# A change to a kernel

A Trainium2 kernel in raw Bass. Each change is traced through the code before it is run; then its result is given, and at the end why.

## The inputs

From the reference program:

~~~python
D_MODEL = 1024
BATCH = 1
SEQ = 256
DEPTH = 1
MIX_WIDTH = D_MODEL
MOBA_HEAD_DIM = 64
MOBA_WIDTH = MIX_WIDTH // 2
MOBA_HEADS = MOBA_WIDTH // MOBA_HEAD_DIM
MOBA_BLOCK = 256
MOBA_TOPK = 3
MOBA_Q_CHUNK = 64
GDN_HEAD_DIM = 128
GDN_WIDTH = MIX_WIDTH - MOBA_WIDTH
GDN_HEADS = GDN_WIDTH // GDN_HEAD_DIM
GDN_CONV = 4
GDN_CHUNK = 64
N_GROUPS = 4
EXPERTS_PER_GROUP = 8
EXPERT_TOPK = 2
EXPERT_FF = D_MODEL // 4
RMS_EPS = 1e-6
IN_SPLITS = (MOBA_WIDTH, MOBA_WIDTH, MOBA_WIDTH, 3 * GDN_WIDTH, GDN_WIDTH, GDN_HEADS, GDN_HEADS)
IN_PROJ_WIDTH = 3 * MOBA_WIDTH + 4 * GDN_WIDTH + 2 * GDN_HEADS
GRID_W = 64
CTX_LEN = 256
HEAD_DIM = 64
A_HEADS = 8
A_KV_HEADS = 2
A_WINDOW = 128
A_BLOCK = 128
B_HEADS = 8
NA_MAX_KH = 8
NA_KW = 16
NA_ROW_BLOCK = 2
A_WIDTH = A_HEADS * HEAD_DIM
A_KV_WIDTH = A_KV_HEADS * HEAD_DIM
B_WIDTH = B_HEADS * HEAD_DIM
MIX_WIDTH_2 = A_WIDTH + B_WIDTH
IN_COLS = A_WIDTH + 2 * A_KV_WIDTH + 3 * B_WIDTH
N_MOD = 6
ROPE_BASE = 10000.0
EPS = 1e-6
def setup_inputs(seed=0):
    out = dict(first_inputs(seed))
    for name, value in second_inputs(seed + 1).items():
        if name != "x":
            out[name + "_2"] = value
    return out
def setup_inputs(seed=0):
    import zlib
    import numpy as np
    out = dict(_drawn_inputs(seed))
    spreads = {}
    factors = {'gdn_norm': 3.549,
     'final_norm': 2.919,
     'b_mod_2': 3.455,
     'norm1_g_2': 6.725,
     'qn_a_2': 8.0,
     'kn_a_2': 8.0,
     'sink_a_2': 8.0,
     'qn_b_2': 8.0,
     'kn_b_2': 8.0,
     'rpb_b_2': 25.646,
     'on_a_2': 13.955,
     'on_b_2': 19.901,
     'norm2_g_2': 3.933}
    for name, (base, spread) in spreads.items():
        noise = np.random.default_rng([zlib.crc32(name.encode()), seed]).standard_normal(out[name].shape)
        drawn = base * np.exp(spread * noise) if base else spread * noise
        out[name] = __import__('jax').numpy.asarray(drawn.astype(out[name].dtype))
    for name, factor in factors.items():
        out[name] = (out[name] * factor).astype(out[name].dtype)
    return out
~~~

## The kernel

This version passes the check below. Parts that the changes do not touch are left out, as marked.

~~~python
from contextlib import ExitStack
import concourse.bass as bass
import numpy as np
from concourse import mybir
F32 = mybir.dt.float32
F32R = mybir.dt.float32r
I32 = mybir.dt.int32
ALU = mybir.AluOpType
ACT = mybir.ActivationFunctionType
AX = mybir.AxisListType.X
P = 128
T = 256
NB = T // P
D = 1024
KD = D // P
# ... lines 16 to 19 left out
GH, GD = 4, 128
# ... lines 21 to 26 left out
EPG = P // SLOTS
ROUNDS = T // SLOTS
PASSES = NE // EPG
GRID = 64
AH, BH, HD = 8, 8, 64
# ... lines 32 to 35 left out
SLOT = 2048
NS = 8
MU = 12
LEVELS = 7
OUTPUTS_AT, SINK_AT, DIVIDE_AT, SQUARES_AT, NORM_AT = 19, 20, 22, 24, 26
MOD_LEVELS, MOD_DELTA, MOD_MIXED = (0, 1, 2, 3, 4, 5, 6), (7, 8, 9), (10, 11)
def constants():
    cols, at = [], {}
# ... lines 44 to 46 left out
        at[name] = (sum(c.shape[1] for c in cols), a.shape[1])
# ... lines 48 to 86 left out
ROWS = {}
# ... lines 88 to 90 left out
    ROWS[_name] = _n
    _n += _k
N_ROWS = _n
def two_blocks(nc, consts, where, i, out):
    with ExitStack() as ctx:
        def sb(name, shape, dt=F32):
            return ctx.enter_context(nc.sbuf_tensor(name, shape, dt))
        def sem(name):
            return ctx.enter_context(nc.semaphore(name))
        C = sb("consts", [P, consts.shape[1]])
# ... lines 101 to 106 stand in the diff
        with ExitStack() as place:
            for name, first, shape in (("hidden_parts", 2048, [P, 2, 2, 512]), ("unit_parts0", 8192, [P, 2, SLOT]),
                                       ("unit_parts1", 13824, [P, 2, SLOT]), ("column_parts", 17920, [P, 2, KD, T]),
                                       ("unit_parts2", 22016, [P, 2, SLOT])):
                if first > end:
# ... lines 112 to 117 stand in the diff
        vc = sb("vec_cols", [P, N_ROWS])
        modT = sb("mod_cols", [P, 48, 2])
        modA = sb("mod_gains", [P, 3, KD])
        wr = sb("w_route", [P, KD, NR])
        qkn = sb("qk_gains", [P, 4, HD])
        head4 = sb("per_head4", [P, 2, 4])
        sink = sb("sinks", [P, AH])
        brow = sb("bmod_rows", [6 * KD, P])
        bcol = sb("bmod_cols", [P, 6 * KD])
        col = sb("small", [P, 512])
        def ar(a, *dims):
            n = int(np.prod(dims))
            v = arena[:, a:a + n]
            if len(dims) == 1:
# ... lines 132 to 138 stand in the diff
        g = ar(8192, GQKV, T)
        convin = ar(11264, GQKV, T + 3)
        bv, DU, PT = ar(11264, NB, GH, P), ar(12288, NB, GH, P), ar(13312, NB, GH, P)
        sq = ar(14372, 8, T)
        X, Y = ar(14372, NB, GH, P), ar(15396, NB, GH, P)
# ... lines 144 to 149 left out
        csil = ar(25380, KD, 32)
        rows = ar(25636, P)
# ... lines 152 to 177 left out
        bias = (ar(6144, BH, T), ar(2048, BH, T))
# ... lines 179 to 182 left out
        PSV = [ctx.enter_context(nc.psum_tensor(f"psv{n}", [P, 512], F32)) for n in range(3)]
        PSA = [ctx.enter_context(nc.psum_tensor(f"psa{n}", [P, 512], F32)) for n in range(3)]
        PSX = [ctx.enter_context(nc.psum_tensor(f"psx{n}", [P, 512], F32)) for n in range(2)]
# ... lines 186 to 191 stand in the diff
        s_pad0, s_pad1, s_pad2, s_bias_rows, bias_done = map(sem, ("s_pad0", "s_pad1", "s_pad2", "s_bias_rows", "bias_done"))
        v_ready, v_free, a_ready, a_free = map(sem, ("v_ready", "v_free", "a_ready", "a_free"))
        mod_ready, mod_copied = sem("mod_ready"), sem("mod_copied")
        power_req, power_done, dve_chain, act_chain = map(sem, ("power_req", "power_done", "dve_chain", "act_chain"))
        moe_unit_used, moe_onehots_picked = sem("moe_unit_used"), sem("moe_onehots_picked")
        unit_landed = [sem(f"unit_landed{n}") for n in range(NS)]
        expert_landed = [sem(f"expert_landed{n}") for n in range(MU)]
        unit2_landed = [sem(f"unit2_landed{n}") for n in range(NS)]
        squares_done, rows_normed, pad_done, silu_done, conv_done, qk_squares_done, qk_normed = map(
            sem, ("squares_done", "rows_normed", "pad_done", "silu_done", "conv_done", "qk_squares_done", "qk_normed"))
# ... lines 202 to 208 stand in the diff
            sem, ("route_exp_req", "route_exp_done", "chosen_done", "trips_ready"))
        moe_onehots_done, moe_tokens_ready, moe_tokens_copied, moe_scatter_ready, moe_scatter_copied, moe_gate_up_done, moe_silu_done, moe_hidden_done, moe_hidden_turned, moe_hidden_copied, moe_down_done, moe_down_copied, moe_sums_ready, moe_sums_added = map(
            sem, ("moe_onehots_done", "moe_tokens_ready", "moe_tokens_copied", "moe_scatter_ready", "moe_scatter_copied", "moe_gate_up_done", "moe_silu_done", "moe_hidden_done", "moe_hidden_turned", "moe_hidden_copied", "moe_down_done",
                  "moe_down_copied", "moe_sums_ready", "moe_sums_added"))
        scores2_done, exps2_done, turned2_done, probs2_copied, heads_squared = map(sem, ("scores2_done", "exps2_done", "turned2_done", "probs2_copied", "heads_squared"))
        upper_done, lower_done, columns_split = map(sem, ("upper_done", "lower_done", "columns_split"))
        qk2_normed, max2_done, sink_req, sink_exp_done, values2_done, values2_copied, heads_divided = map(
            sem, ("qk2_normed", "max2_done", "sink_req", "sink_exp_done", "values2_done", "values2_copied", "heads_divided"))
        mlp_gate_summed, mlp_up_summed = sem("mlp_gate_summed"), sem("mlp_up_summed")
        mlp_bank_ready, mlp_down_done, mlp_gate_done, mlp_hidden_done, mlp_sum_done, result_done, dbg = map(
            sem, ("mlp_bank_ready", "mlp_down_done", "mlp_gate_done", "mlp_hidden_done", "mlp_sum_done", "result_done", "dbg"))
# ... lines 220 to 222 left out
        gab = col[:, 8:24].rearrange("p (b n) -> p b n", b=NB)
        beta = col[:, 24:32].rearrange("p (b n) -> p b n", b=NB)
        gl = col[:, 32:40].rearrange("p (b n) -> p b n", b=NB)
# ... lines 226 to 230 left out
        gt = col[:, 76:100].rearrange("p (n b k) -> p n b k", n=3, b=NB)
        alog = col[:, 100:104]
# ... lines 233 to 245 left out
        def slot_of(n):
            return ring[:, n % NS, :]
        pre = []
        def unit512(lst, w, c0, ncols=512):
            kk = SLOT // ncols
            for k0 in range(0, KD, kk):
                lst.append((ncols, w[k0 * P:(k0 + kk) * P, c0:c0 + ncols].rearrange("(k p) n -> p k n", p=P)))
# ... lines 253 to 263 stand in the diff
            unit512(pre, w_out, n * 512)
        for n in MOD_MIXED:
            unit512(pre, w_mod, n * 512)
        w_in2 = i["w_in_2"].rearrange("l d n -> (l d) n")
        unit512(pre, w_in2, 512, 256)
# ... lines 269 to 281 left out
        def load_expert_unit(sp, n, e0):
            v = mview(n).rearrange("p (e n) -> p e n", e=EPG)
            if n < KD:
                up_half, pair = divmod(n, 4)
                src = (w_gate, w_up)[up_half][bass.ds(e0, EPG), :, :].rearrange("e (p k) f -> p e (k f)", k=KD)
                sp.dma_start(v, src[:, :, pair * 2 * FF:(pair + 1) * 2 * FF]).then_inc(expert_landed[n], 32)
            else:
                half, fc = divmod(n - KD, 2)
                src = w_down[bass.ds(e0, EPG), fc * P:(fc + 1) * P, half * 512:half * 512 + 512]
# ... lines 291 to 298 left out
        for c0 in (0, 1280, 768, 1792):
# ... lines 300 to 314 left out
        SB, TB = (PSA[0], PSA[1], PSA[2], PSV[2]), (PSV[0], PSV[1])
# ... lines 316 to 328 left out
        at = {}
        freed, freed2 = [], []
        @block.tensor
        def _(pe):
            def split_product(o, l, r, first, last):
                pe.matmul(o, l[0], r[0], start=first, stop=False)
                pe.matmul(o, l[1], r[0], start=False, stop=False)
                return pe.matmul(o, l[0], r[1], start=False, stop=last)
            nv = na = nu = 0
            def v_bank():
                nonlocal nv
                nv += 1
                if nv > 3:
                    pe.wait_ge(v_free, nv - 3)
                return PSV[(nv - 1) % 3]
            def a_bank():
                nonlocal na
                na += 1
                if na > 3:
                    pe.wait_ge(a_free, na - 3)
                return PSA[(na - 1) % 3]
            def unit(k=1):
                nonlocal nu
                got = []
                for _ in range(k):
                    pe.wait_ge(unit_landed[nu % NS], 16 * (nu // NS + 1))
                    ncols, src = pre[nu]
                    got.append(slot_view(nu, ncols, src))
                    nu += 1
                return got
            ident = c("ident")
# ... lines 360 to 379 left out
            pe.transpose(bank[:, 0:KD], rows[0:KD, :], ident[0:KD, 0:KD]).then_inc(v_ready, 1)
            keep_busy(6)
            pe.wait_ge(rows_normed, 1)
            turn(hn)
            pe.wait_ge(v_free, nv)
            pe.wait_ge(a_free, na)
            def cols_T(units):
                for pair in range(2):
                    bank = a_bank()
                    for cc in range(2):
                        for k in range(KD):
                            w = units[k // 4][:, k % 4, (2 * pair + cc) * P:(2 * pair + cc + 1) * P]
                            mm = pe.matmul(bank[:, cc * T:(cc + 1) * T], w, hT[:, k, :],
# ... lines 393 to 408 stand in the diff
                units = unit(2)
                bank = mod_bank(n)
                before = [m for m in range(n) if mod_bank(m) is bank]
                if before:
                    pe.wait_ge(mod_copied, before[-1] + 1)
                for r in range(2):
                    for j in range(4):
                        k = 4 * r + j
                        mm = pe.matmul(bank[32 * j:32 * j + 32, :], csil[:, k, :], units[r][:, j, :],
                                       start=(r == 0), stop=(r == 1))
                mm.then_inc(mod_ready, 1)
                freed.extend([(mod_ready, n + 1)] * 2)
            def mod_sums(n):
# ... lines 422 to 426 left out
                mm.then_inc(v_ready, 1)
                if n in (4, 5, 10, 11):
                    bank = v_bank()
                    pe.matmul(bank[:], c("sumrow"), mod_part(n), start=True, stop=True).then_inc(v_ready, 1)
                at["mod", n] = nv
            def mod_tiles(tiles):
                for m, n in enumerate(tiles):
                    mod_products(n)
# ... lines 435 to 457 stand in the diff
                mm = pe.matmul(bank[:, 4 * b:4 * b + 4], c("upto"), gl[:, b, :], start=True, stop=True)
            mm.then_inc(v_ready, 1)
            pe.wait_ge(decay_rows_done, 1)
            for b in range(NB):
# ... lines 462 to 471 stand in the diff
                bank = v_bank()
                for h in range(GH):
                    mm = pe.transpose(bank[:, h * P:(h + 1) * P], g[:, 8 + h, b * P:(b + 1) * P], ident)
                mm.then_inc(v_ready, 1)
# ... lines 476 to 478 left out
            mm.then_inc(v_ready, 1)
            for b in range(NB):
# ... lines 481 to 484 left out
                mm.then_inc(v_ready, 1)
                at["BT"] = nv
                bank = v_bank()
                for h in range(GH):
# ... lines 489 to 512 stand in the diff
                            mm = pe.matmul(bank[:, h * P:(h + 1) * P], Y[:, b, h, :], Wm[:, b, h, :],
                                           start=True, stop=True)
                        mm.then_inc(a_ready, 1)
                    bank = a_bank()
# ... lines 517 to 519 left out
                    mm.then_inc(a_ready, 1)
            def moba_scores(h):
                if h == 0:
                    pe.wait_ge(a_free, qk_at)
# ... lines 524 to 538 left out
            def moba_values(h, p_at):
                pe.wait_ge(v_free, p_at)
                q0 = MD * (h % 2)
                if h > 0 and h % 2 == 0:
                    pe.wait_ge(moba_values_copied, h // 2)
# ... lines 544 to 548 left out
                mm.then_inc(moba_values_done, 1)
            prev_p = None
            for n in range(LEVELS + 1):
                if n < LEVELS:
                    level_w(n)
                    w_at = nv
                moba_scores(n)
# ... lines 556 to 562 stand in the diff
                    mod_sums(MOD_LEVELS[n])
            moba_values(MH - 1, prev_p)
            pe.wait_ge(a_free, na)
            bank = v_bank()
            for h in range(GH):
                mm = pe.matmul(bank[:, h * P:(h + 1) * P], Y[:, 0, h, :], bv[:, 0, h, :], start=True, stop=True)
            mm.then_inc(v_ready, 1)
# ... lines 570 to 575 left out
            mm.then_inc(v_ready, 1)
# ... lines 577 to 750 left out
            def unit2(n):
                pe.wait_ge(unit2_landed[n % NS], 16 * (n // NS + 1))
                ncols, src = post[n]
# ... lines 754 to 797 left out
            def scores2(p):
                steps = []
                for n in (2 * p, 2 * p + 1):
# ... lines 801 to 804 left out
                    if kind == 0:
                        r0, ch, kch, qT, kT, kcT = HD * (h // 4), h % 4, 0, qaT, kaT, kcaT
                        plain, masked = (0, P) if b == 0 else (P, 0)
# ... lines 808 to 906 left out
            def hidden(w, bank, fc, t_0, t_1):
                for k in range(KD):
                    hi, lo = (w_[:, k, fc * P:(fc + 1) * P] for w_ in w)
# ... lines 910 to 959 left out
        def _(sp):
            for b in range(NB):
                sp.dma_start(xres[:, b, :], i["x"][0, b * P:(b + 1) * P, :]).then_inc(s_x[b], 16)
            v = lambda name: i[name]
            def stream(first, end):
                for n in range(first, end):
# ... lines 966 to 971 stand in the diff
                              ("norm2", v("norm2_g_2").rearrange("l (c p) -> (l c) p", p=P)),
                              ("on_a", v("on_a_2").rearrange("l (c p) -> (l c) p", p=P)),
                              ("on_b", v("on_b_2").rearrange("l (c p) -> (l c) p", p=P)),
                              ("conv", v("conv_w").rearrange("l i (c p) -> (l i c) p", p=P)),
# ... lines 976 to 980 left out
                sp.dma_start(rows[r0:r0 + src.shape[0], :], src).then_inc(s_gain if name == "attn" else s_rows, 16)
                if name == "attn":
                    stream(0, 2)
            sp.dma_start(brow[:], v("b_mod_2").rearrange("l (n c) -> (l n) c", c=P)).then_inc(s_rows, 16)
            stream(2, 4)
            sp.dma_start(C[:, FIRST:], i["consts"][:, FIRST:]).then_inc(s_const, 16)
            sp.dma_start(head4[:, 0, :], v("A_log").broadcast_to((P, 4))).then_inc(s_small, 16)
# ... lines 988 to 991 left out
            for which in range(2):
                c0 = (2 + 3 * which) * D
# ... lines 994 to 1035 left out
        def _(act):
            na = 0
            nch = 0
            def link(ins):
                nonlocal nch
                nch += 1
                ins.then_inc(act_chain, 1)
                act.wait_ge(act_chain, nch)
# ... lines 1044 to 1053 left out
            def turned(dst, scale=None, shift=None, pairs=(1, 3)):
                for kp in pairs:
                    bank = a_take()
                    for kk in range(2):
# ... lines 1058 to 1063 left out
                        else:
                            ins = act.activation(dst[:, k, :], b_, ACT.Identity, scale=scale[:, k:k + 1],
                                                 bias=shift[:, k:k + 1])
                    ins.then_inc(a_free, 1)
            for b in range(NB):
                act.wait_ge(s_x[b], 16)
# ... lines 1070 to 1080 stand in the diff
                act.activation(convin[:, 2 * n:2 * n + 2, 3:], bank[:].rearrange("p (c t) -> p c t", c=2),
                               ACT.Copy).then_inc(a_free, 1)
            def conv_silu(n):
                act.wait_ge(conv_done, n + 1)
                act.activation(g[:, 4 * n:4 * n + 4, :], g[:, 4 * n:4 * n + 4, :], ACT.Silu).then_inc(silu_done, 1)
            def conv_squares(n):
                act.wait_ge(silu_done, n + 1)
                act.activation(sq[:, 4 * n:4 * n + 4, :], g[:, 4 * n:4 * n + 4, :], ACT.Square).then_inc(qk_squares_done, 1)
            def moba_inputs(n):
# ... lines 1090 to 1116 stand in the diff
                    act.wait_ge(v_ready, at["mod", n - 2])
                act.activation(mod_part(n), mod_bank(n)[:], ACT.Copy).then_inc(mod_copied, 1)
            act.wait_ge(log_decay_done, 2)
            act.activation(gam[:], Gc[:], ACT.Exp).then_inc(decay_exp_done, 1)
            act.wait_ge(decay_arg_done, 1)
# ... lines 1122 to 1134 stand in the diff
            def moba_exp(h):
                act.wait_ge(moba_max_done, h + 1)
                if h >= 2:
                    act.wait_ge(v_ready, at["E", h - 2])
                for b in range(NB):
                    s0, n = b * P, (b + 1) * P
                    ins = act.activation(mE[:, h % 2, s0:s0 + n], mS[:, h % 2, s0:s0 + n], ACT.Exp,
                                         bias=mmax[:, 2 * (h % 2) + b:2 * (h % 2) + b + 1],
                                         accum_out=msum[:, 2 * (h % 2) + b:2 * (h % 2) + b + 1])
                ins.then_inc(moba_exp_done, 1)
            def x_moba(pair):
                act.wait_ge(moba_values_done, 2 * pair + 2)
                act.activation(mixT[:, pair, :], PSX[0][:, 0:T], ACT.Copy).then_inc(moba_values_copied, 1)
# ... lines 1148 to 1211 left out
            for b in range(NB):
                for r2 in range(2):
                    src = bass.AP(tensor=rpb_pad.tensor, offset=(7 - 2 * b - r2) * GRID,
# ... lines 1215 to 1262 left out
            def upper(q):
                kind, n = mlp[q]
                u_ = at["mlp"] + 3 * n + kind
# ... lines 1266 to 1292 left out
        def _(dve):
            nv = nch = nrs = nsq = 0
            vec = nc.vector
            def link(ins):
                nonlocal nch
                nch += 1
                ins.then_inc(dve_chain, 1)
                dve.wait_ge(dve_chain, nch)
# ... lines 1301 to 1328 left out
            def normed(src, dst):
# ... lines 1330 to 1335 left out
                ins.then_inc(rows_normed, 1)
            def heads(v, n=GH):
                return v.rearrange("p (h j) -> p h j", h=n)
            def spread(v, n):
                return v.unsqueeze(2).broadcast_to((P, v.shape[1], n))
            bank = v_take()
            vec.tensor_copy(vc[:, 0:KD], bank[:, 0:KD]).then_inc(v_free, 1)
# ... lines 1343 to 1348 stand in the diff
                for cc in range(4 * n, 4 * n + 4):
                    w = [vc[:, ROWS["conv"] + r * GQKV + cc:ROWS["conv"] + r * GQKV + cc + 1] for r in range(TAPS)]
                    link(vec.tensor_scalar(g[:, cc, :], convin[:, cc, 0:T], w[0], None, ALU.mult))
                    for r in range(1, TAPS):
                        ins = vec.scalar_tensor_tensor(g[:, cc, :], convin[:, cc, r:r + T], w[r], g[:, cc, :],
                                                       ALU.mult, ALU.add)
                        if r < TAPS - 1 or cc < 4 * n + 3:
                            link(ins)
                ins.then_inc(conv_done, 1)
            bank = v_take()
            vec.tensor_copy(vc[:, KD:], bank[:, KD:N_ROWS])
# ... lines 1360 to 1366 stand in the diff
            vec.tensor_copy(gab[:, 1, :], bank[:, 0:8]).then_inc(v_free, 1)
            dve.wait_ge(v_free, nv)
            dve.wait_ge(s_small, 16 * 7)
            dtb = head4[:, 1, :].unsqueeze(1).broadcast_to((P, NB, 4))
# ... lines 1371 to 1377 stand in the diff
            def qk_norm1(n):
                dve.wait_ge(a_free, at["sums"] - 2 + 2 * n)
                dve.wait_ge(silu_done, n + 1)
                link(vec.reciprocal(sq[:, 4 * n:4 * n + 4, :], sq[:, 4 * n:4 * n + 4, :]))
# ... lines 1382 to 1392 stand in the diff
                for h in range(GH):
                    ins = vec.tensor_scalar(grows[:, b, h * P:(h + 1) * P], c("upto"), gl[:, b, h:h + 1], None, ALU.mult)
            ins.then_inc(decay_rows_done, 1)
# ... lines 1396 to 1401 stand in the diff
            dve.wait_ge(v_free, nv)
            vec.tensor_scalar(nbeta[:], beta[:], -1.0, None, ALU.mult).then_inc(log_decay_done, 1)
            def mod_cols(n):
                bank = v_take()
                vec.tensor_tensor(modT[:, 4 * n:4 * n + 4, :], bank[:, 0:8].rearrange("p (k r) -> p k r", k=4),
                                  bcol[:, 4 * n:4 * n + 4].unsqueeze(2).broadcast_to((P, 4, 2)),
                                  ALU.add).then_inc(v_free, 1)
                if n in (4, 5, 10, 11):
# ... lines 1410 to 1413 left out
                    vec.tensor_tensor(gv, gv, bank[:], ALU.add).then_inc(v_free, 1)
            for b in range(NB):
                bank = v_take()
                if b == 0:
                    dve.wait_ge(log_decay_done, 2)
# ... lines 1419 to 1421 left out
                for h in range(GH):
                    ins = vec.scalar_tensor_tensor(DU[:, b, h, :], bank[:, h * P:(h + 1) * P], Gc[:, b, h:h + 1],
                                                   c("future"), ALU.subtract, ALU.subtract)
# ... lines 1425 to 1430 stand in the diff
            bank = v_take()
            dve.wait_ge(decay_exp_done, 2)
            vec.tensor_tensor(kdec[:], heads(bank[:]), spread(kd, P), ALU.mult).then_inc(v_free, 1)
            dve.wait_ge(decay_done, 1)
            for b in range(NB):
                bank = v_take()
# ... lines 1437 to 1447 stand in the diff
                bank = v_take()
                if h >= 2:
                    dve.wait_ge(moba_exp_done, h - 1)
                vec.scalar_tensor_tensor(mS[:, h % 2, :], bank[:, 0:384], MD ** -0.5, c("causal"),
                                         ALU.mult, ALU.add).then_inc(v_free, 1)
# ... lines 1453 to 1466 left out
            def moba_turned(h):
                bank = v_take()
                if h >= 2:
                    dve.wait_ge(moba_values_done, h - 1)
# ... lines 1471 to 1477 stand in the diff
                if n < LEVELS:
                    mod_cols(MOD_LEVELS[n])
            bank = v_take()
# ... lines 1481 to 1514 left out
            for hp in range(2):
                bank = v_take()
                vec.tensor_scalar(mixT[:, 4 + 2 * hp:6 + 2 * hp, :], bank[:].rearrange("p (h t) -> p h t", h=2),
                                  vc[:, ROWS["gdn"]:ROWS["gdn"] + 1], None, ALU.mult).then_inc(v_free, 1)
            nsq += 2
            dve.wait_ge(squares_done, nsq)
            rsqrt(ss5[:, 0:2], rs5[:, 0:2], D)
            for b in range(NB):
                ins = vec.tensor_scalar(hnc[:, b, :], hnc[:, b, :], rs5[:, b:b + 1], None, ALU.mult)
            ins.then_inc(rows_normed, 1)
# ... lines 1525 to 1530 stand in the diff
                    for kp in (2 * half, 2 * half + 1):
                        bank = v_take()
                        vec.tensor_copy(xT[:, 2 * kp:2 * kp + 2, :],
# ... lines 1534 to 1659 left out
            for n in range(2):
# ... lines 1661 to 1663 left out
                for w_ in range(2):
                    def part(v_, w__):
# ... lines 1666 to 1751 left out
            for n in range(NT + 4):
                if n < NT:
# ... lines 1754 to 1756 left out
                    src = SB[n % 4][:]
# ... lines 1758 to 1796 left out
            def lower(q):
                dve.wait_ge(upper_done, q + 1)
                kind, n = mlp[q]
                hi, lo = (unit_parts[q % 3][:, m, :] for m in range(2))
                vec.tensor_tensor(lo, slot_of(NPRE + at["mlp"] + 3 * n + kind), hi, ALU.subtract).then_inc(lower_done, 1)
            def split_columns(b):
                dve.wait_ge(v_free, nv)
                dve.wait_ge(a_free, at["h", b])
                hi, lo = (col_parts[:, m, :, b * P:(b + 1) * P] for m in range(2))
# ... lines 1806 to 1824 left out
            for n in range(FP):
# ... lines 1826 to 1839 left out
                hi, lo = hid_parts[:, n % 2, 0, :], hid_parts[:, n % 2, 1, :]
# ... lines 1841 to 1855 left out
        def _(pool):
            nrs = 0
            pl = nc.gpsimd
            def power(dst):
# ... lines 1860 to 1862 left out
                pl.tensor_tensor(dst, dst, c("neghalf")[:, 0:dst.shape[1]], ALU.pow).then_inc(power_done, 1)
            pl.memset(csil[:], 0.0).then_inc(csil_ready, 1)
            pl.memset(convin[:, :, 0:TAPS - 1], 0.0).then_inc(pad_done, 1)
            pl.memset(padr[0:BH, :], 0.0).then_inc(s_pad0, 1)
# ... lines 1867 to 1869 left out
            pool.dma_start(padr[0:BH, 48:48 + 15 * 64].rearrange("h (r c) -> h r c", c=64)[:, :, 0:31],
                           i["rpb_b_2"].rearrange("l h r c -> (l h) r c")).then_inc(s_pad1, 16)
# ... lines 1872 to 1881 stand in the diff
                if n >= 2:
                    pool.wait_ge(v_ready, at["W", n - 2])
                mask = c(f"level{n}").unsqueeze(1).broadcast_to((P, NB * GH, P))
                pl.tensor_tensor(BTm[:, n % 2].rearrange("p b (h j) -> p (b h) j", h=GH),
                                 BT.rearrange("p b (h j) -> p (b h) j", h=GH), mask, ALU.mult).then_inc(level_masked, 1)
# ... lines 1887 to 1891 left out
            for b in range(NB):
                mask = c("columns")[:, b * T:(b + 1) * T].unsqueeze(1).broadcast_to((P, BH, T))
                pl.tensor_tensor(bias[b], bias[b], mask, ALU.add).then_inc(bias_done, 1)
# ... lines 1895 to 1918 left out
~~~

## The check

Each version is built for the chip and then run in the instruction-level simulator with its race detector on. The run must end, and the outputs must be finite and agree with the reference within bounds. A version can fail by a data race, a semaphore race, a deadlock, NaN or inf, wrong values, a read of memory that it has not written, or a refusal by the build. The simulator fills memory that was never written with NaN and refuses most reads of bytes that still belong to an earlier tile.

## Change 1, to the kernel above

~~~diff
--- before.py
+++ after.py
@@ -101,6 +101,9 @@
         def c(name):
             a, n = where[name]
             return C[:, a:a + n]
+        with ExitStack() as place:
+            ring_parts = place.enter_context(nc.sbuf_tensor("ring_parts", [P, NS, SLOT], F32R))
+            row_lo = place.enter_context(nc.sbuf_tensor("row_lo", [P, KD, T], F32R))
         ring = sb("ring", [P, NS, SLOT])
         xres = sb("residual", [P, NB, D])
         parts, end = {}, 0
@@ -112,6 +115,16 @@
                     place.enter_context(nc.sbuf_tensor(f"before_{name}", [P, first - end], F32))
                 parts[name] = place.enter_context(nc.sbuf_tensor(name, shape, F32R))
                 end = first + int(np.prod(shape[1:]))
+        first, end = {}, 0
+        with ExitStack() as place:
+            for name, at_, shape in (("first_upper0", 0, [P, SLOT]), ("row_hi", 2048, [P, KD, T]),
+                                     ("first_upper2", 20004, [P, SLOT]), ("first_upper1", 22308, [P, SLOT])):
+                if at_ > end:
+                    place.enter_context(nc.sbuf_tensor(f"before_{name}", [P, at_ - end], F32))
+                first[name] = place.enter_context(nc.sbuf_tensor(name, shape, F32R))
+                end = at_ + int(np.prod(shape[1:]))
+        row_hi = first["row_hi"]
+        first_upper = [first[f"first_upper{n}"] for n in range(3)]
         hid_parts, col_parts = parts["hidden_parts"], parts["column_parts"]
         unit_parts = [parts[f"unit_parts{n}"] for n in range(3)]
         arena = sb("arena", [P, 28836])
@@ -132,7 +145,7 @@
                 return v
             names = "abcd"[:len(dims)]
             return v.rearrange(f"p ({' '.join(names)}) -> p {' '.join(names)}", **dict(zip(names[1:], dims[1:])))
-        hn, hT = ar(0, NB, D), ar(2048, KD, T)
+        hn, hT = ar(0, NB, D), ar(20004, KD, T)
         Wm, u = ar(0, NB, GH, P), ar(1024, NB, GH, P)
         BTm = ar(17956, 2, NB, 512)
         qk, v_nat, z = ar(4096, 8, T), ar(6144, NB, 512), ar(7168, NB, 512)
@@ -186,6 +199,8 @@
         rpb_pad = nc.dram_tensor("rpb_pad", (BH, 1024), F32, kind="Internal").ap()
         out_sum_ready, out_sum_added = sem("out_sum_ready"), sem("out_sum_added")
         gained, route_gained, logits_ready, logits_taken = map(sem, ("gained", "route_gained", "logits_ready", "logits_taken"))
+        first_upper_done, first_lower_done, first_rows_used, row_hi_done, row_split = map(
+            sem, ("first_upper_done", "first_lower_done", "first_rows_used", "row_hi_done", "row_split"))
         s_ident, s_const, s_gain, s_gate, s_rows, s_small, s_wr = map(sem, ("s_ident", "s_const", "s_gain", "s_gate", "s_rows", "s_small", "s_wr"))
         s_x = [sem(f"s_x{b}") for b in range(NB)]
         s_ctx, s_fin_bc, s_ffn_bc, s_out = map(sem, ("s_ctx", "s_fin_bc", "s_ffn_bc", "s_out"))
@@ -202,7 +217,7 @@
         log_decay_done, decay_rows_done, decay_exp_done, decay_arg_done, decay_done, csil_ready, csil_done, softplus_req, softplus_done = map(
             sem, ("log_decay_done", "decay_rows_done", "decay_exp_done", "decay_arg_done", "decay_done", "csil_ready", "csil_done", "softplus_req",
                   "softplus_done"))
-        inverse_started, level_masked, moba_values_done, moba_values_copied = map(sem, ("inverse_started", "level_masked", "moba_values_done", "moba_values_copied"))
+        level_masked, moba_values_done, moba_values_copied = map(sem, ("level_masked", "moba_values_done", "moba_values_copied"))
         moba_max_done, moba_exp_done, moba_probs_done, delta_out_done, first_block_done, attention_added = map(
             sem, ("moba_max_done", "moba_exp_done", "moba_probs_done", "delta_out_done", "first_block_done", "attention_added"))
         route_exp_req, route_exp_done, chosen_done, trips_ready = map(
@@ -253,11 +268,15 @@
         w_in = i["w_in"].rearrange("l d n -> (l d) n")
         w_mod = i["w_mod_2"].rearrange("l d n -> (l d) n")
         w_out = i["w_out"].rearrange("l d n -> (l d) n")
-        for c0 in (1536, 2048, 2560):
-            unit512(pre, w_in, c0)
+        unit512(pre, w_in, 1536)
         pre.append((8, w_in[:, 3584:3592].rearrange("(k p) n -> p k n", p=P)))
-        for c0 in (1024, 0, 512, 3072):
-            unit512(pre, w_in, c0)
+        FIRST_SPLIT = len(pre)
+        for c0 in (2048, 2304, 2560, 2816):
+            unit512(pre, w_in, c0, 256)
+        unit512(pre, w_in, 1024)
+        for c0 in (0, 256, 512, 768):
+            unit512(pre, w_in, c0, 256)
+        unit512(pre, w_in, 3072)
         for n in range(MOD_MIXED[0]):
             unit512(pre, w_mod, n * 512)
         for n in range(2):
@@ -393,16 +412,49 @@
                                            start=(k == 0), stop=(k == KD - 1))
                     mm.then_inc(a_ready, 1)
                 freed.extend([(a_ready, na)] * 2)
-            def rows_nat(units, take, ready, ncols=512, blocks=range(NB)):
-                for b in blocks:
+            def rows_nat(units, take, ready, ncols=512):
+                for b in range(NB):
                     bank = take()
                     for k in range(KD):
                         per = KD // len(units)
                         mm = pe.matmul(bank[:, 0:ncols], hT[:, k, b * P:(b + 1) * P], units[k // per][:, k % per, :],
                                        start=(k == 0), stop=(k == KD - 1))
                     mm.then_inc(ready, 1)
-                if b == NB - 1:
-                    freed.extend([(ready, nv if ready is v_ready else na)] * len(units))
+                freed.extend([(ready, nv if ready is v_ready else na)] * len(units))
+            def split_unit():
+                nonlocal nu
+                pe.wait_ge(first_lower_done, nu - FIRST_SPLIT + 1)
+                ncols, src = pre[nu]
+                parts_ = (first_upper[(nu - FIRST_SPLIT) % 3][:], ring_parts[:, nu % NS, :])
+                nu += 1
+                return [v.rearrange("p (k n) -> p k n", n=ncols) for v in parts_]
+            def split_cols():
+                hi, lo = split_unit()
+                bank = a_bank()
+                for cc in range(2):
+                    for k in range(KD):
+                        mm = split_product(bank[:, cc * T:(cc + 1) * T], [w[:, k, cc * P:(cc + 1) * P] for w in (hi, lo)],
+                                           [r[:, k, :] for r in (row_hi, row_lo)], k == 0, k == KD - 1)
+                mm.then_inc(a_ready, 1)
+                freed.append((a_ready, na))
+            rows_used = 0
+            def split_rows(take, ready):
+                nonlocal rows_used
+                banks = [take(), take()]
+                for part in range(2):
+                    hi, lo = split_unit()
+                    for b in range(NB):
+                        for kk in range(4):
+                            k = 4 * part + kk
+                            mm = split_product(banks[b][:], [r[:, k, b * P:(b + 1) * P] for r in (row_hi, row_lo)],
+                                               [w[:, kk, :] for w in (hi, lo)], k == 0, k == KD - 1)
+                        if part == 1:
+                            mm.then_inc(ready, 1)
+                    if part == 0:
+                        mm.then_inc(first_rows_used, 1)
+                        rows_used += 1
+                        freed.append((first_rows_used, rows_used))
+                freed.append((ready, nv if ready is v_ready else na))
             def mod_products(n):
                 if n == 0:
                     pe.wait_ge(csil_done, 1)
@@ -435,23 +487,24 @@
                     if m > 0:
                         mod_sums(n - 1)
                 mod_sums(tiles[-1])
-            for n in range(3):
-                cols_T(unit(2))
-                if n == 0:
-                    pe.wait_ge(s_rows, 16 * len(ROWS))
-                    bank = v_bank()
-                    pe.transpose(bank[:, 0:N_ROWS], rows[0:N_ROWS, :], ident[0:N_ROWS, 0:N_ROWS])
-                    pe.transpose(bank[:, N_ROWS:N_ROWS + 6 * KD], brow[:],
-                                 ident[0:6 * KD, 0:6 * KD]).then_inc(v_ready, 1)
+            cols_T(unit(2))
+            pe.wait_ge(s_rows, 16 * len(ROWS))
+            bank = v_bank()
+            pe.transpose(bank[:, 0:N_ROWS], rows[0:N_ROWS, :], ident[0:N_ROWS, 0:N_ROWS])
+            pe.transpose(bank[:, N_ROWS:N_ROWS + 6 * KD], brow[:], ident[0:6 * KD, 0:6 * KD]).then_inc(v_ready, 1)
             rows_nat(unit(1), v_bank, v_ready, 8)
+            pe.wait_ge(row_split, 1)
+            for _ in range(4):
+                split_cols()
             pe.wait_ge(s_const, 16)
             for n in range(4):
                 pe.wait_ge(qk_squares_done, n // 2 + 1)
                 bank = a_bank()
                 pe.matmul(bank[:], c("ones"), sq[:, 2 * n:2 * n + 2, :], start=True, stop=True).then_inc(a_ready, 1)
             at["sums"] = na
-            rows_nat(unit(2), v_bank, v_ready)
-            cols_T(unit(2))
+            split_rows(v_bank, v_ready)
+            split_cols()
+            split_cols()
             pe.wait_ge(log_decay_done, 1)
             bank = v_bank()
             for b in range(NB):
@@ -462,10 +515,11 @@
                 bank = v_bank()
                 pe.matmul(bank[:], c("ones"), grows[:, b, :],
                           start=True, stop=True).then_inc(v_ready, 1)
-            cols_T(unit(2))
+            split_cols()
+            split_cols()
             qk_at = na
-            z_units = unit(2)
-            rows_nat(z_units, a_bank, a_ready, blocks=(0,))
+            split_rows(a_bank, a_ready)
+            at["z"] = na
             pe.wait_ge(silu_done, 3)
             pe.wait_ge(qk_normed, 2)
             for b in range(NB):
@@ -489,24 +543,30 @@
                     mm = pe.matmul(bank[:, h * P:(h + 1) * P], g[:, 4 + h, b * P:(b + 1) * P],
                                    g[:, h, b * P:(b + 1) * P], start=True, stop=True)
                 mm.then_inc(v_ready, 1)
-            rows_nat(z_units, a_bank, a_ready, blocks=(1,))
-            at["z"] = na
+            mod_products(MOD_LEVELS[0])
             def level_w(n):
                 pe.wait_ge(level_masked, n + 1)
-                if n == 0:
-                    pe.wait_ge(inverse_started, 2)
-                else:
+                if n > 0:
                     pe.wait_ge(a_free, na)
                 for b in range(NB):
                     bank = v_bank()
                     for h in range(GH):
-                        mm = pe.matmul(bank[:, h * P:(h + 1) * P], BTm[:, n % 2, b, h * P:(h + 1) * P], X[:, b, h, :],
-                                       start=True, stop=True)
+                        masked = BTm[:, n % 2, b, h * P:(h + 1) * P]
+                        if n == 0:
+                            mm = pe.transpose(bank[:, h * P:(h + 1) * P], masked, ident)
+                        else:
+                            mm = pe.matmul(bank[:, h * P:(h + 1) * P], masked, X[:, b, h, :], start=True, stop=True)
                     mm.then_inc(v_ready, 1)
                 at["W", n] = nv
             def level_xy(n, w_at):
                 pe.wait_ge(v_free, w_at)
                 for b in range(NB):
+                    if n == 0:
+                        bank = a_bank()
+                        for h in range(GH):
+                            mm = pe.transpose(bank[:, h * P:(h + 1) * P], X[:, b, h, :], ident)
+                        mm.then_inc(a_ready, 1)
+                        continue
                     if n < LEVELS - 1:
                         bank = a_bank()
                         for h in range(GH):
@@ -556,7 +616,8 @@
                 if n > 0:
                     moba_values(n - 1, prev_p)
                 if n < LEVELS:
-                    mod_products(MOD_LEVELS[n])
+                    if n > 0:
+                        mod_products(MOD_LEVELS[n])
                     level_xy(n, w_at)
                 prev_p = moba_turn(n)
                 if n < LEVELS:
@@ -966,6 +1027,9 @@
                     ncols, src = pre[n]
                     if n >= NS:
                         sp.wait_ge(*freed[n - NS])
+                    if n == FIRST_SPLIT + 12 + NS:
+                        for b in range(NB):
+                            sp.dma_start(xres[:, b, :], i["x"][0, b * P:(b + 1) * P, :]).then_inc(s_x[b], 16)
                     sp.dma_start(slot_view(n, ncols, src), src).then_inc(unit_landed[n % NS], 16)
             for name, src in (("attn", v("attn_norm").rearrange("l (c p) -> (l c) p", p=P)),
                               ("norm1", v("norm1_g_2").rearrange("l (c p) -> (l c) p", p=P)),
@@ -1070,11 +1134,19 @@
                 act.activation(hn[:, b, :], xres[:, b, :], ACT.Square, accum_out=ss[:, b:b + 1]).then_inc(squares_done, 1)
             act.wait_ge(v_free, 1)
             turned(hT, vc[:, ROWS["attn"]:ROWS["attn"] + KD])
-            act.wait_ge(s_const, 16)
-            act.wait_ge(csil_ready, 1)
-            act.wait_ge(v_free, 4)
-            act.activation(csil[:, :, 0], vc[:, ROWS["c"]:ROWS["c"] + KD], ACT.Silu)
-            act.activation(csil[:, :, 1], vc[:, ROWS["c_ctx"]:ROWS["c_ctx"] + KD], ACT.Silu).then_inc(csil_done, 1)
+            act.wait_ge(v_free, 3)
+            act.wait_ge(a_free, 2)
+            act.activation(row_hi[:], hT, ACT.Copy).then_inc(row_hi_done, 1)
+            def first_upper_part(s):
+                u_ = FIRST_SPLIT + s
+                act.wait_ge(unit_landed[u_ % NS], 16 * (u_ // NS + 1))
+                if s >= 2:
+                    act.wait_ge(*freed[u_ - 3])
+                if s == 2:
+                    act.wait_ge(row_split, 1)
+                act.activation(first_upper[s % 3][:], slot_of(u_), ACT.Copy).then_inc(first_upper_done, 1)
+            first_upper_part(0)
+            first_upper_part(1)
             act.wait_ge(pad_done, 1)
             def conv_inputs(n):
                 bank = a_take()
@@ -1090,27 +1162,43 @@
                 bank = a_take()
                 act.activation(qk[:, 2 * n:2 * n + 2, :], bank[:].rearrange("p (c t) -> p c t", c=2),
                                ACT.Copy).then_inc(a_free, 1)
-            for n in range(4):
-                conv_inputs(n)
+            conv_inputs(0)
+            conv_inputs(1)
+            act.wait_ge(s_const, 16)
+            act.wait_ge(csil_ready, 1)
+            act.wait_ge(v_free, 4)
+            act.activation(csil[:, :, 0], vc[:, ROWS["c"]:ROWS["c"] + KD], ACT.Silu)
+            act.activation(csil[:, :, 1], vc[:, ROWS["c_ctx"]:ROWS["c_ctx"] + KD], ACT.Silu).then_inc(csil_done, 1)
+            first_upper_part(2)
             conv_silu(0)
             conv_squares(0)
+            conv_inputs(2)
+            first_upper_part(3)
+            act.wait_ge(softplus_req, 1)
+            link(act.activation(gt[:, 1, :, :], gt[:, 1, :, :], ACT.Exp, scale=-1.0))
+            act.activation(gt[:, 1, :, :], gt[:, 1, :, :], ACT.Ln, bias=c("ones")[:, 0:1])
+            act.activation(beta[:], gab[:, :, 4:8], ACT.Sigmoid)
+            act.activation(alog[:], head4[:, 0, :], ACT.Exp).then_inc(softplus_done, 1)
+            conv_inputs(3)
+            first_upper_part(4)
             conv_inputs(4)
+            first_upper_part(5)
             conv_silu(1)
             conv_squares(1)
             conv_inputs(5)
+            first_upper_part(6)
             for n in range(4):
                 bank = a_take()
                 act.activation(sq[:, 2 * n:2 * n + 2, :], bank[:].rearrange("p (c t) -> p c t", c=2), ACT.Sqrt,
                                scale=(float(GD) if n < 2 else 1.0),
                                bias=(c("epsq") if n < 2 else c("epsk"))).then_inc(a_free, 1)
-            act.wait_ge(softplus_req, 1)
-            link(act.activation(gt[:, 1, :, :], gt[:, 1, :, :], ACT.Exp, scale=-1.0))
-            act.activation(gt[:, 1, :, :], gt[:, 1, :, :], ACT.Ln, bias=c("ones")[:, 0:1])
-            act.activation(beta[:], gab[:, :, 4:8], ACT.Sigmoid)
-            act.activation(alog[:], head4[:, 0, :], ACT.Exp).then_inc(softplus_done, 1)
+            first_upper_part(7)
             conv_silu(2)
+            first_upper_part(8)
             moba_inputs(0)
+            first_upper_part(9)
             moba_inputs(1)
+            first_upper_part(10)
             def x_mod(n):
                 act.wait_ge(mod_ready, n + 1)
                 if n >= 2:
@@ -1122,13 +1210,14 @@
             act.activation(kd[:], kd_arg[:], ACT.Exp).then_inc(decay_exp_done, 1)
             act.activation(DU[:], DU[:], ACT.Exp).then_inc(decay_done, 1)
             moba_inputs(2)
+            first_upper_part(11)
             moba_inputs(3)
             for b in range(NB):
                 bank = a_take()
                 act.activation(z[:, b, :], bank[:], ACT.Silu).then_inc(a_free, 1)
             def level_xy(n):
                 for b in range(NB):
-                    for dst in ([X] if n < LEVELS - 1 else []) + [Y]:
+                    for dst in ([X] if 0 < n < LEVELS - 1 else []) + [Y]:
                         bank = a_take()
                         act.activation(dst[:, b, :, :], bank[:].rearrange("p (h j) -> p h j", h=GH),
                                        ACT.Copy).then_inc(a_free, 1)
@@ -1343,6 +1432,16 @@
             normed(xres, hn)
             dve.wait_ge(v_free, 1)
             turned(hT, vc[:, ROWS["attn"]:ROWS["attn"] + KD])
+            def first_lower_part(s):
+                dve.wait_ge(first_upper_done, s + 1)
+                u_ = FIRST_SPLIT + s
+                vec.tensor_tensor(ring_parts[:, u_ % NS, :], slot_of(u_), first_upper[s % 3][:],
+                                  ALU.subtract).then_inc(first_lower_done, 1)
+            dve.wait_ge(row_hi_done, 1)
+            dve.wait_ge(rows_normed, 1)
+            vec.tensor_tensor(row_lo[:], hT, row_hi[:], ALU.subtract).then_inc(row_split, 1)
+            first_lower_part(0)
+            first_lower_part(1)
             dve.wait_ge(pad_done, 1)
             def conv(n):
                 dve.wait_ge(a_free, 2 + 2 * (n + 1))
@@ -1360,7 +1459,7 @@
             vec.tensor_copy(bcol[:], bank[:, N_ROWS:N_ROWS + 6 * KD]).then_inc(v_free, 1)
             dve.wait_ge(v_free, nv)
             conv(0)
-            conv(1)
+            first_lower_part(2)
             bank = v_take()
             vec.tensor_copy(gab[:, 0, :], bank[:, 0:8]).then_inc(v_free, 1)
             bank = v_take()
@@ -1371,7 +1470,18 @@
             link(vec.tensor_tensor(gt[:, 0], gab[:, :, 0:4], dtb, ALU.add))
             link(vec.scalar_tensor_tensor(gt[:, 1], gt[:, 0], -1.0, gt[:, 0], ALU.mult, ALU.max))
             vec.tensor_scalar(gt[:, 2], gt[:, 0], 0.0, None, ALU.max).then_inc(softplus_req, 1)
+            first_lower_part(3)
+            dve.wait_ge(softplus_req, 1)
+            dve.wait_ge(softplus_done, 1)
+            link(vec.tensor_tensor(gt[:, 0], gt[:, 1], gt[:, 2], ALU.add))
+            vec.scalar_tensor_tensor(gl[:], gt[:, 0], -1.0, alog.unsqueeze(1).broadcast_to((P, NB, 4)),
+                                     ALU.mult, ALU.mult).then_inc(log_decay_done, 1)
+            conv(1)
+            first_lower_part(4)
+            first_lower_part(5)
             conv(2)
+            first_lower_part(6)
+            first_lower_part(7)
             dve.wait_ge(s_wr, 32)
             vec.tensor_tensor(wr[:], wr[:], vc[:, ROWS["ffn"]:ROWS["ffn"] + KD].unsqueeze(2).broadcast_to((P, KD, NR)),
                               ALU.mult).then_inc(route_gained, 1)
@@ -1382,11 +1492,7 @@
                 vec.tensor_tensor(g[:, 4 * n:4 * n + 4, :], g[:, 4 * n:4 * n + 4, :], sq[:, 4 * n:4 * n + 4, :],
                                   ALU.mult).then_inc(qk_normed, 1)
             qk_norm1(0)
-            dve.wait_ge(softplus_req, 1)
-            dve.wait_ge(softplus_done, 1)
-            link(vec.tensor_tensor(gt[:, 0], gt[:, 1], gt[:, 2], ALU.add))
-            vec.scalar_tensor_tensor(gl[:], gt[:, 0], -1.0, alog.unsqueeze(1).broadcast_to((P, NB, 4)),
-                                     ALU.mult, ALU.mult).then_inc(log_decay_done, 1)
+            first_lower_part(8)
             dve.wait_ge(log_decay_done, 1)
             dve.wait_ge(s_const, 16)
             for b in range(NB):
@@ -1396,6 +1502,8 @@
             for b in range(NB):
                 bank = v_take()
                 vec.tensor_copy(v_nat[:, b, :], bank[:]).then_inc(v_free, 1)
+            first_lower_part(9)
+            first_lower_part(10)
             qk_norm1(1)
             bank = v_take()
             vec.tensor_copy(Gc[:], bank[:, 0:8].rearrange("p (b n) -> p b n", b=NB)).then_inc(v_free, 1)
@@ -1425,6 +1533,7 @@
                 ins.then_inc(v_free, 1)
             dve.wait_ge(decay_exp_done, 1)
             vec.scalar_tensor_tensor(bgam, beta[:, 1, :], -1.0, gam[:, 1, :], ALU.mult, ALU.mult).then_inc(decay_arg_done, 1)
+            first_lower_part(11)
             for b in range(NB):
                 bank = v_take()
                 vec.tensor_tensor(bv[:, b], heads(bank[:]), spread(beta[:, b, :], P), ALU.mult).then_inc(v_free, 1)
@@ -1437,11 +1546,11 @@
                 vec.tensor_tensor(heads(BT[:, b, :]), heads(bank[:]), DU[:, b], ALU.mult).then_inc(v_free, 1)
                 bank = v_take()
                 vec.tensor_tensor(PT[:, b], heads(bank[:]), DU[:, b], ALU.mult).then_inc(v_free, 1)
-            def level_w():
+            def level_w(dst):
                 for b in range(NB):
                     bank = v_take()
                     for h in range(GH):
-                        ins = vec.scalar_tensor_tensor(Wm[:, b, h, :], bank[:, h * P:(h + 1) * P],
+                        ins = vec.scalar_tensor_tensor(dst[:, b, h, :], bank[:, h * P:(h + 1) * P],
                                                        nbeta[:, b, h:h + 1], c("ident"), ALU.mult, ALU.add)
                     ins.then_inc(v_free, 1)
             def moba_max(h):
@@ -1471,7 +1580,7 @@
                 vec.tensor_copy(mP[:, h % 2, :], bank[:, 0:384]).then_inc(v_free, 1)
             for n in range(LEVELS + 1):
                 if n < LEVELS:
-                    level_w()
+                    level_w(X if n == 0 else Wm)
                 moba_max(n)
                 moba_norm(n)
                 moba_turned(n)
@@ -1525,6 +1634,8 @@
             for m in range(2 * NB):
                 half, b = divmod(m, 2)
                 dve.wait_ge(out_sum_ready, m + 1)
+                if half == 0:
+                    dve.wait_ge(s_x[b], 32)
                 xv = xres[:, b, half * 512:half * 512 + 512]
                 vec.tensor_tensor(xv, xv, out_banks[m][:], ALU.add).then_inc(out_sum_added, 1)
                 if b == NB - 1:
@@ -1872,10 +1983,6 @@
             pool.wait_ge(s_pad1, 16)
             pool.dma_start(rpb_pad, padr[0:BH, :]).then_inc(s_pad2, 16)
             pool.wait_ge(s_const, 16)
-            pool.wait_ge(qk_normed, 2)
-            start = c("ident").unsqueeze(1).broadcast_to((P, NB * GH, P))
-            for dst in (X, Y):
-                pl.tensor_copy(dst.rearrange("p b h j -> p (b h) j"), start).then_inc(inverse_started, 1)
             for n in range(LEVELS):
                 if n == 0:
                     pool.wait_ge(v_free, at["BT"])
~~~

### Trace

1. Hunks in order.
 - Allocation: `ring_parts` (16384 words) and `row_lo` (2048) lie under `ring` and `residual`; `first_upper0/2/1` and `row_hi` lie under the arena, with `at_` 0, 20004, 22308 and 2048.
 - `hT` moves from 2048 to 20004.
 - Five semaphores are added; `inverse_started` is removed.
 - The unit list is recut.
 - PE gains `split_unit`, `split_cols` and `split_rows`; `rows_nat` loses `blocks`.
 - PE order changes: z is done at once, `mod_products(MOD_LEVELS[0])` moves earlier, and level 0 uses transposes.
 - SP reloads `xres` at unit `FIRST_SPLIT + 12 + NS`.
 - ACT gains `row_hi` and `first_upper_part(0..11)`, with csil and softplus moved.
 - DVE gains `row_lo` and `first_lower_part(0..11)`; `level_w(dst)` writes X at level 0; it waits on `s_x` 32.
 - Pool loses the identity copies.

2. Overlays. The first `place` closes before `ring` is allocated, so both begin at one address: `ring` has 8*2048 = 16384 words and `residual` 2*1024 = 2048, matching `row_lo`. The second loop has ascending `at_` 0, 2048, 20004, 22308 with `end` 2048, 4096, 22052, 24356; all fit in 28836. `csil` (25380) and `rows` (25636) are clear of them, and BTm ends at 17956+2048 = 20004, exactly where `hT` starts. Total space is unchanged.

3. Unit count. `SLOT // 256 = 8`, so a 256-column unit covers all K in one entry; a 512-column matrix takes two. Units 0, 1 are 1536, unit 2 the 8 columns, so `FIRST_SPLIT` = 3. Then 4+2+4+2 = 12 split units, 3 to 14; mod starts at 15. PE consumes: four `split_cols` (3–6), `split_rows` (7, 8), four `split_cols` (9–12), `split_rows` (13, 14). `freed` grows in that order: [3..6] are a_ready 5..8, [7] first_rows_used 1, [8] v_ready 8, [9..12] a_ready 13..16, then [13], [14], and [15], [16] are mod_ready 1.

4. Is `row_hi` read from a finished `hT`, and is `hn` free for `first_upper0`? ACT waits `v_free` 3 and `a_free` 2. The gain transpose is v 1; the four banks of `turn(hn)` are v 2, 3 and a 1, 2. All four have been copied, so PE has finished with `hn` and both halves of `hT` are written.

5. `row_lo` overwrites `xres`. DVE waits `row_hi_done` and `rows_normed` 1, so `normed` has finished reading, and that stands behind ACT's squares. PE reads `row_lo` only after `row_split`. The reload happens at n = 23, after `sp.wait_ge(*freed[15])`, mod_ready 1. PE issues that mod product after every split product, and the Trainium skill's TensorE page says MATMULs start and complete in program order. So all reads of `row_lo` are over. DVE's first residual add waits `s_x[b]` 32 for both b in half 0 (m = 0, 1).

6. Does `first_upper2` overwrite `hT` too soon? At s = 2, `act.wait_ge(*freed[u_ - 3])` is freed[2], the v_ready of `rows_nat(unit(1))`, the last printed PE read of `hT`. `row_split` covers DVE's read and, through `row_hi_done`, ACT's own. Closed.

7. Reuse of the three upper buffers. s = 3 waits freed[3], the product of split 0; s = 7 waits first_rows_used 1, split 4; s = 11 waits freed[11], split 8. PE had waited `first_lower_done` before each product, so DVE's read is over too. In the ring, DVE writes the slot in place after ACT's read (`first_upper_done`), and the next DMA into it waits on that unit's `freed`. ACT's landing value for u = 8 is 32, and n = 16 cannot land before freed[8]. Each ring count is met only by its own unit.

8. Could the three engines wait in a cycle?
 - Start: up0 and up1 precede ci0 and ci1; low0 and low1 precede DVE's v 4 copy, which ACT's `v_free` 4 needs. conv(0) needs a_free 4, given by ci1. up2 needs v_ready 6; PE's banks 5, 6 need v_free 2, 3.
 - ACT ci2 needs a 5, from low0. up3 needs a_ready 5. `softplus_req` follows low2 and two gab banks; low3 follows that and needs up3, which ACT issues before waiting for `softplus_req`. DVE then waits `softplus_done`, which ACT reaches without ci3.
 - Middle: a 7 needs a_free 4 and low2; a 8 needs a_free 5 and low3. conv(1) needs a_free 6 (ci3), conv(2) a_free 8 (ci5). The sums a 9–12 need a_free 6–9 and both squares. up7 needs first_rows_used 1, which needs low4, v_free 4 and 5; DVE has these done before low7.
 - Late: a 13 needs low6; a 14 low7. up9 and up10 follow. `decay_rows_done` follows low8, needing up8 (v_ready 8, from low5). PE's row-sum banks v 10, 11 need v_free 7, 8, the `v_nat` copies. split 8 and 9 need low8, low9.
 - Last: ACT reaches up11 after DU's Exp, which needs `decay_arg_done`; DVE issues that before low11. PE's z banks a 17, 18 need a_free 14, 15; a_free 15 is `moba_inputs(2)`, before up11. PE part 1 waits low11. No cycle on these lines.

9. Operands. Both stationary parts and both moving parts are F32R, written by ACT or DVE. Outputs are 256 or 512 columns in one bank. In `split_cols` the second half's `start` clears written bits, but the first half is already complete and its data stays, as the skill's PSUM page states. `split_rows` uses separate banks for b = 0, 1. The omitted lo·lo product is tiny beside the two cross terms.

10. Level 0. With X = Y = identity, the former first product was masked^T; `pe.transpose(..., masked, ident)` gives the same. DVE writes `ident - beta*...` straight into X. Formerly X = Y^T·W = W and Y its transpose; now Y = transpose(X), behind `pe.wait_ge(v_free, w_at)`. ACT takes just one bank per b for n = 0 (`0 < n < LEVELS - 1`), matching PE's `continue`. Is Y or X read unwritten? Level 1 waits `a_free` na for Y, and X came from level 0.

11. The removed Pool block carried `qk_normed` 2, guarding sq, which shares X's bytes. DVE now writes X from a bank PE fills after its own `qk_normed` 2 wait; Y is written by ACT later still. Pool's masking still waits `v_free` at["BT"].

12. The early mod product needs `csil_done`, now given after ci1, and units 15, 16, behind freed[7], [8]. Its bank is chosen on a left-out line, though no earlier mod use exists and `moba_values` comes after it. `mod_sums(0)` and ACT's copy keep their order.

13. Other tenants of 0..4096, 20004..22052 and 22308..24356 are on left-out lines, in part. Wm is first written at level 1 and `mS` after the score banks, both behind all split products.

14. No fault follows from the printed lines. The riskiest access is `row_lo` over `residual`; it is closed by `sp.wait_ge(*freed[n - NS])` at n = 23 with DVE's wait for 32. The forecast is a pass, with the unseen arena names as the remaining doubt.

Verdict before the run: it passes the check (chance of passing: 82 in 100).

### Result

The version passed the check.

## Why change 1 passed

A near version deadlocked:

~~~text
DeadlockException: Deadlock detected!
simulate(): machine quiescent with 24 timeline(s) still parked — deadlock:
  core 0 I-3579: parked on SemWait { wait: SyncWait { sync_type: semaphore, id: 108, ant_name: Some("first_rows_used"), wait_mode: sem_ge_imm, wait_value: Some(2), wait_reg: None }, receive_overhead_ns: 0 }
  core 0 I-3950: parked on SemWait { wait: SyncWait { sync_type: semaphore, id: 176, ant_name: Some("log_decay_done"), wait_mode: sem_ge_imm, wait_value: Some(2), wait_reg: None }, receive_overhead_ns: 8 }
[cut]
~~~

From that version to this one:

~~~diff
--- before.py
+++ after.py
@@ -1506,5 +1506,4 @@
             first_lower_part(10)
             qk_norm1(1)
-            first_lower_part(11)
             bank = v_take()
             vec.tensor_copy(Gc[:], bank[:, 0:8].rearrange("p (b n) -> p b n", b=NB)).then_inc(v_free, 1)
@@ -1535,4 +1534,5 @@
             dve.wait_ge(decay_exp_done, 1)
             vec.scalar_tensor_tensor(bgam, beta[:, 1, :], -1.0, gam[:, 1, :], ALU.mult, ALU.mult).then_inc(decay_arg_done, 1)
+            first_lower_part(11)
             for b in range(NB):
                 bank = v_take()
~~~

The change could most easily have broken where the last split unit meets the decay work. `first_lower_part(11)` begins with `dve.wait_ge(first_upper_done, s + 1)`, so it waits for 12. ACT gives the twelfth count only in `first_upper_part(11)`, which its program order places after `act.wait_ge(log_decay_done, 2)`, the decay exps and `moba_inputs(2)`.

In the near version `first_lower_part(11)` stood before the `Gc` copy. DVE issues the second `log_decay_done` increment, on `nbeta`, after that copy. DVE therefore waited for ACT, and ACT waited for DVE.

The message fits. The wait of I-3950 for `log_decay_done` 2 is likely ACT's. The wait of I-3579 for `first_rows_used` 2 is likely SP's for unit 21, through `freed[13]`. PE cannot finish that half of z, because its bank a 18 needs `a_free` 15 and `moba_inputs(2)` gives that. The printed part of the message, two of its 24 parked timelines, names neither the engines nor DVE's own wait.

The passing version puts `first_lower_part(11)` right after the `bgam` line that increments `decay_arg_done`. By then both waits of ACT's decay exps are met, and PE needs the part only for the second half of z, before the `bv` transposes.

The rule comes from the code: a wait on one engine must not precede an increment that its setter needs.

The trace in hindsight. The forecast was right. Step 8 decided it: it put `first_upper_part(11)` after ACT's decay exps and saw that DVE issues `decay_arg_done` "before low11". It did not say that `log_decay_done` 2 must also come first, which is the wait the near version shows. Step 4 rests on the left-out `turn`, step 12 on the left-out `mod_bank`, and step 13 on arena tenants printed only in part. The run settles these doubts for the simulator alone; a chip was not run.

To carry over. When a split operand adds a hand-off between two in-order engines, place the half that waits for the other after every increment the other engine must see before it reaches its own half. Trace that for the last unit as well as the first.
